# Local low-part subtraction for one more cross-memory weight strip, and a new route for the first half of the output columns

A Trainium2 kernel in raw Bass, reviewed for correctness before it was run.

## The reference

~~~python
import math
import jax, jax.numpy as jnp
from jax import lax
import numpy as np
import jax
import jax.numpy as jnp
D_MODEL = 1024
BATCH = 1
SEQ = 512
DEPTH = 1
CHUNK = 64
Q_BLOCK = 128
N_MEM = 256
MIX_WIDTH = D_MODEL
FOX_WIDTH = MIX_WIDTH // 2
HGRN_WIDTH = MIX_WIDTH - FOX_WIDTH
FOX_HEAD_DIM = 64
FOX_HEADS = FOX_WIDTH // FOX_HEAD_DIM
HGRN_KEY_DIM = 128
HGRN_HEADS = HGRN_WIDTH // HGRN_KEY_DIM
HGRN_VAL_DIM = HGRN_WIDTH // HGRN_HEADS
X_HEADS = 4
X_HEAD_DIM = D_MODEL // X_HEADS
D_FF = 4 * D_MODEL
EPS = 1e-6
SPLITS = (FOX_WIDTH, FOX_WIDTH, FOX_WIDTH, FOX_HEADS, HGRN_WIDTH, HGRN_WIDTH, HGRN_WIDTH, HGRN_WIDTH)
IN_COLS = sum(SPLITS)
def rmsnorm(x, g):
    xf = x.astype(jnp.float32)
    y = xf * lax.rsqrt(jnp.mean(xf * xf, axis=-1, keepdims=True) + EPS)
    return (y * g.astype(jnp.float32)).astype(x.dtype)
def fox_attention(q, k, v, log_f):
    b_, h_, s_, d_ = q.shape
    nb = s_ // Q_BLOCK
    scale = 1.0 / math.sqrt(d_)
    F = jnp.cumsum(log_f, axis=-1)
    qb = q.reshape(b_, h_, nb, Q_BLOCK, d_).transpose(2, 0, 1, 3, 4)
    Fb = F.reshape(b_, h_, nb, Q_BLOCK).transpose(2, 0, 1, 3)
    pos = jnp.arange(s_, dtype=jnp.int32).reshape(nb, Q_BLOCK)
    key_pos = jnp.arange(s_, dtype=jnp.int32)
    def block(args):
        qi, Fi, pi = args
        s = jnp.einsum('bhqd,bhkd->bhqk', qi, k).astype(jnp.float32) * scale
        s = s + Fi[..., None] - F[:, :, None, :]
        mask = pi[:, None] >= key_pos[None, :]
        s = jnp.where(mask, s, -jnp.inf)
        p = jax.nn.softmax(s, axis=-1)
        return jnp.einsum('bhqk,bhkd->bhqd', p.astype(v.dtype), v)
    out = lax.map(block, (qb, Fb, pos))
    return out.transpose(1, 2, 0, 3, 4).reshape(b_, h_, s_, d_)
def hgrn2_chunkwise(q, f_logit, i, lb):
    b_, s_, _ = q.shape
    n_c = s_ // CHUNK
    def heads(t, d):
        return t.astype(jnp.float32).reshape(b_, n_c, CHUNK, HGRN_HEADS, d).transpose(1, 0, 3, 2, 4)
    lbh = lb.astype(jnp.float32).reshape(HGRN_HEADS, 1, HGRN_KEY_DIM)
    f = lbh + (1.0 - lbh) * jax.nn.sigmoid(heads(f_logit, HGRN_KEY_DIM))
    kk = 1.0 - f
    g = jnp.log(f)
    qq = jax.nn.silu(heads(q, HGRN_KEY_DIM))
    ii = heads(i, HGRN_VAL_DIM)
    causal = jnp.tril(jnp.ones((CHUNK, CHUNK), dtype=bool))
    def step(state, inp):
        qc, kc, ic, gc = inp
        bcum = jnp.cumsum(gc, axis=2)
        diff = bcum[:, :, :, None, :] - bcum[:, :, None, :, :]
        decay = jnp.exp(jnp.where(causal[:, :, None], diff, -jnp.inf))
        attn = jnp.einsum('bhtd,bhsd,bhtsd->bhts', qc, kc, decay)
        intra = jnp.einsum('bhts,bhsv->bhtv', attn, ic)
        inter = jnp.einsum('bhtd,bhdv->bhtv', qc * jnp.exp(bcum), state)
        b_last = bcum[:, :, -1]
        k_dec = kc * jnp.exp(b_last[:, :, None, :] - bcum)
        new_state = jnp.exp(b_last)[..., None] * state + jnp.einsum('bhsd,bhsv->bhdv', k_dec, ic)
        return new_state, intra + inter
    s0 = jnp.zeros((b_, HGRN_HEADS, HGRN_KEY_DIM, HGRN_VAL_DIM), jnp.float32)
    _, outs = lax.scan(step, s0, (qq, kk, ii, g))
    return outs.transpose(1, 0, 3, 2, 4).reshape(b_, s_, HGRN_HEADS, HGRN_VAL_DIM)
def memory_cross_attention(h, mem_n, w_q, w_kv, w_o):
    b_, s_, _ = h.shape
    m_ = mem_n.shape[1]
    q = (h @ w_q).reshape(b_, s_, X_HEADS, X_HEAD_DIM)
    kv = mem_n @ w_kv
    k, v = jnp.split(kv, 2, axis=-1)
    k = k.reshape(b_, m_, X_HEADS, X_HEAD_DIM)
    v = v.reshape(b_, m_, X_HEADS, X_HEAD_DIM)
    s = jnp.einsum('bshd,bmhd->bhsm', q, k).astype(jnp.float32) / math.sqrt(X_HEAD_DIM)
    p = jax.nn.softmax(s, axis=-1)
    o = jnp.einsum('bhsm,bmhd->bshd', p.astype(v.dtype), v).reshape(b_, s_, D_MODEL)
    return o @ w_o
def first_inputs(seed: int = 0) -> dict:
    key = jax.random.key(seed)
    ks = jax.random.split(key, 20)
    nrm = lambda k, shape, s: jax.random.normal(k, shape, jnp.float32) * s
    gain = lambda k, shape: 1.0 + 0.02 * jax.random.normal(k, shape, jnp.float32)
    return {
        "x": nrm(ks[0], (BATCH, SEQ, D_MODEL), 1.0),
        "mem": nrm(ks[1], (BATCH, N_MEM, D_MODEL), 1.0),
        "norm_mix_g": gain(ks[2], (DEPTH, D_MODEL)),
        "w_in": nrm(ks[3], (DEPTH, D_MODEL, IN_COLS), D_MODEL ** -0.5),
        "fox_f_bias": 1.0 + 0.1 * jax.random.normal(ks[4], (DEPTH, FOX_HEADS), jnp.float32),
        "hgrn_lb_logits": nrm(ks[5], (DEPTH + 1, HGRN_WIDTH), 0.1),
        "hgrn_norm_g": gain(ks[6], (DEPTH, HGRN_VAL_DIM)),
        "w_out": nrm(ks[7], (DEPTH, MIX_WIDTH, D_MODEL), MIX_WIDTH ** -0.5),
        "norm_x_g": gain(ks[8], (DEPTH, D_MODEL)),
        "norm_mem_g": gain(ks[9], (DEPTH, D_MODEL)),
        "w_xq": nrm(ks[10], (DEPTH, D_MODEL, D_MODEL), D_MODEL ** -0.5),
        "w_xkv": nrm(ks[11], (DEPTH, D_MODEL, 2 * D_MODEL), D_MODEL ** -0.5),
        "w_xo": nrm(ks[12], (DEPTH, D_MODEL, D_MODEL), D_MODEL ** -0.5),
        "norm_ff_g": gain(ks[13], (DEPTH, D_MODEL)),
        "w1": nrm(ks[14], (DEPTH, D_MODEL, D_FF), D_MODEL ** -0.5),
        "w2": nrm(ks[15], (DEPTH, D_FF, D_MODEL), D_FF ** -0.5),
        "final_norm_g": gain(ks[16], (D_MODEL,)),
    }
def first_block(x, mem, norm_mix_g, w_in, fox_f_bias, hgrn_lb_logits, hgrn_norm_g, w_out,
              norm_x_g, norm_mem_g, w_xq, w_xkv, w_xo, norm_ff_g, w1, w2, final_norm_g):
    b_, s_, _ = x.shape
    lbs = jnp.cumsum(jax.nn.softmax(hgrn_lb_logits.astype(jnp.float32), axis=0), axis=0)
    split_idx = list(np.cumsum(SPLITS)[:-1])
    h = x
    for l in range(DEPTH):
        hn = rmsnorm(h, norm_mix_g[l])
        proj = hn @ w_in[l]
        fq, fk, fv, ff, gq, gf, gi, gg = jnp.split(proj, split_idx, axis=-1)
        to_heads = lambda t: t.reshape(b_, s_, FOX_HEADS, FOX_HEAD_DIM).transpose(0, 2, 1, 3)
        log_f = jax.nn.log_sigmoid((ff + fox_f_bias[l]).astype(jnp.float32)).transpose(0, 2, 1)
        fox_out = fox_attention(to_heads(fq), to_heads(fk), to_heads(fv), log_f)
        fox_out = fox_out.transpose(0, 2, 1, 3).reshape(b_, s_, FOX_WIDTH)
        rec = hgrn2_chunkwise(gq, gf, gi, lbs[l])
        rec = rmsnorm(rec, hgrn_norm_g[l]) * jax.nn.silu(
            gg.astype(jnp.float32).reshape(b_, s_, HGRN_HEADS, HGRN_VAL_DIM))
        rec = rec.reshape(b_, s_, HGRN_WIDTH).astype(h.dtype)
        h = h + jnp.concatenate([fox_out, rec], axis=-1) @ w_out[l]
        mem_n = rmsnorm(mem, norm_mem_g[l])
        h = h + memory_cross_attention(rmsnorm(h, norm_x_g[l]), mem_n, w_xq[l], w_xkv[l], w_xo[l])
        u = rmsnorm(h, norm_ff_g[l]) @ w1[l]
        h = h + jnp.square(jax.nn.relu(u)) @ w2[l]
    return rmsnorm(h, final_norm_g)
CONV_CH = D_MODEL
CONV_K = 31
D_INNER = 2 * D_MODEL
HEAD_DIM = 64
N_HEADS = D_INNER // HEAD_DIM
N_GROUPS = 8
HEADS_PER_GROUP = N_HEADS // N_GROUPS
D_STATE = 128
SSM_CONV_K = 4
XBC_CH = D_INNER + 2 * N_GROUPS * D_STATE
FFN_HIDDEN = ((8 * D_MODEL // 3 + 255) // 256) * 256
RMS_EPS = 1e-6
LN_EPS = 1e-5
OFF_Z = 2 * CONV_CH
OFF_XBC = OFF_Z + D_INNER
OFF_DT = OFF_XBC + XBC_CH
OFF_GATE = OFF_DT + N_HEADS
IN_COLS_2 = OFF_GATE + 2 * D_MODEL
def rms_norm(x, g):
    xf = x.astype(jnp.float32)
    y = xf * lax.rsqrt(jnp.mean(xf * xf, axis=-1, keepdims=True) + RMS_EPS)
    return (y * g.astype(jnp.float32)).astype(x.dtype)
def layer_norm(x, g, b):
    xf = x.astype(jnp.float32)
    mu = jnp.mean(xf, axis=-1, keepdims=True)
    xc = xf - mu
    y = xc * lax.rsqrt(jnp.mean(xc * xc, axis=-1, keepdims=True) + LN_EPS)
    return (y * g.astype(jnp.float32) + b.astype(jnp.float32)).astype(x.dtype)
def causal_depthwise_conv(u, w, b):
    k, ch = w.shape
    y = lax.conv_general_dilated(
        u, w[:, None, :], window_strides=(1,), padding=[(k - 1, 0)],
        dimension_numbers=("NWC", "WIO", "NWC"), feature_group_count=ch)
    return y + b
def conformer_conv_branch(u_glu, glu_b, dw_w, dw_b, ln_g, ln_b, pw_w, pw_b):
    u = u_glu + glu_b
    val, gt = jnp.split(u, 2, axis=-1)
    v = val * jax.nn.sigmoid(gt)
    v = causal_depthwise_conv(v, dw_w, dw_b)
    v = jax.nn.silu(layer_norm(v, ln_g, ln_b))
    return v @ pw_w + pw_b
def ssd_chunked(x, dt, a, b_mat, c_mat, d_skip):
    bsz, seqlen = x.shape[0], x.shape[1]
    nc = seqlen // CHUNK
    G, R = N_GROUPS, HEADS_PER_GROUP
    x = x.reshape(bsz, nc, CHUNK, G, R, HEAD_DIM)
    dt = dt.reshape(bsz, nc, CHUNK, G, R)
    b_mat = b_mat.reshape(bsz, nc, CHUNK, G, D_STATE)
    c_mat = c_mat.reshape(bsz, nc, CHUNK, G, D_STATE)
    a_dt = jnp.transpose(dt * a.reshape(G, R), (0, 3, 4, 1, 2))
    a_cs = jnp.cumsum(a_dt, axis=-1)
    xdt = x * dt[..., None]
    causal = jnp.tril(jnp.ones((CHUNK, CHUNK), dtype=bool))
    seg = a_cs[..., :, None] - a_cs[..., None, :]
    decay_in = jnp.exp(jnp.where(causal, seg, -jnp.inf))
    cb = jnp.einsum("bclgn,bcsgn->bgcls", c_mat, b_mat)
    y_diag = jnp.einsum("bgcls,bgrcls,bcsgrp->bclgrp", cb, decay_in, xdt)
    decay_to_end = jnp.exp(a_cs[..., -1:] - a_cs)
    chunk_states = jnp.einsum("bclgn,bgrcl,bclgrp->bcgrpn", b_mat, decay_to_end, xdt)
    chunk_decay = jnp.exp(a_cs[..., -1])
    def step(carry, inp):
        s_c, dec_c = inp
        return carry * dec_c[..., None, None] + s_c, carry
    init = jnp.zeros((bsz, G, R, HEAD_DIM, D_STATE), jnp.float32)
    _, prev = lax.scan(step, init, (jnp.moveaxis(chunk_states, 1, 0),
                                    jnp.moveaxis(chunk_decay, -1, 0)))
    prev = jnp.moveaxis(prev, 0, 1)
    y_off = jnp.einsum("bclgn,bcgrpn,bgrcl->bclgrp", c_mat, prev, jnp.exp(a_cs))
    y = y_diag + y_off + x * d_skip.reshape(G, R)[..., None]
    return y.reshape(bsz, seqlen, N_HEADS * HEAD_DIM)
def ssd_branch(z, xbc, dt_raw, conv_w, conv_b, dt_bias, a_log, d_skip, norm_g, out_w):
    f32 = jnp.float32
    bsz, seqlen = z.shape[0], z.shape[1]
    xbc = jax.nn.silu(causal_depthwise_conv(xbc, conv_w, conv_b))
    gn = N_GROUPS * D_STATE
    xs = xbc[..., :D_INNER]
    bm = xbc[..., D_INNER:D_INNER + gn]
    cm = xbc[..., D_INNER + gn:]
    dt = jax.nn.softplus(dt_raw.astype(f32) + dt_bias.astype(f32))
    a = -jnp.exp(a_log.astype(f32))
    y = ssd_chunked(xs.astype(f32).reshape(bsz, seqlen, N_HEADS, HEAD_DIM), dt, a,
                    bm.astype(f32).reshape(bsz, seqlen, N_GROUPS, D_STATE),
                    cm.astype(f32).reshape(bsz, seqlen, N_GROUPS, D_STATE),
                    d_skip.astype(f32))
    y = y * jax.nn.silu(z.astype(f32))
    yg = y.reshape(bsz, seqlen, N_GROUPS, D_INNER // N_GROUPS)
    yg = yg * lax.rsqrt(jnp.mean(yg * yg, axis=-1, keepdims=True) + RMS_EPS)
    y = (yg.reshape(bsz, seqlen, D_INNER) * norm_g.astype(f32)).astype(z.dtype)
    return y @ out_w
def second_inputs(seed: int = 0) -> dict:
    key = jax.random.key(seed)
    ks = jax.random.split(key, 24)
    f32 = jnp.float32
    def nrm(k, shape, scale):
        return jax.random.normal(k, shape, f32) * scale
    def gain(k, n):
        return 1.0 + 0.05 * jax.random.normal(k, (DEPTH, n), f32)
    u = jax.random.uniform(ks[13], (DEPTH, N_HEADS), f32)
    dt0 = jnp.exp(u * (math.log(0.1) - math.log(1e-3)) + math.log(1e-3))
    dt_bias = dt0 + jnp.log(-jnp.expm1(-dt0))
    a_log = jnp.log(jax.random.uniform(ks[14], (DEPTH, N_HEADS), f32, 1.0, 16.0))
    return {
        "x": nrm(ks[0], (BATCH, SEQ, D_MODEL), 1.0),
        "mix_pre_g": gain(ks[1], D_MODEL),
        "w_in": nrm(ks[2], (DEPTH, D_MODEL, IN_COLS_2), D_MODEL ** -0.5),
        "gate_b": nrm(ks[3], (DEPTH, 2 * D_MODEL), 0.02),
        "glu_b": nrm(ks[4], (DEPTH, 2 * CONV_CH), 0.02),
        "conv_dw_w": nrm(ks[5], (DEPTH, CONV_K, CONV_CH), CONV_K ** -0.5),
        "conv_dw_b": nrm(ks[6], (DEPTH, CONV_CH), 0.02),
        "conv_ln_g": gain(ks[7], CONV_CH),
        "conv_ln_b": nrm(ks[8], (DEPTH, CONV_CH), 0.02),
        "conv_pw_w": nrm(ks[9], (DEPTH, CONV_CH, D_MODEL), CONV_CH ** -0.5),
        "conv_pw_b": nrm(ks[10], (DEPTH, D_MODEL), 0.02),
        "ssm_conv_w": nrm(ks[11], (DEPTH, SSM_CONV_K, XBC_CH), SSM_CONV_K ** -0.5),
        "ssm_conv_b": nrm(ks[12], (DEPTH, XBC_CH), 0.02),
        "dt_bias": dt_bias,
        "a_log": a_log,
        "d_skip": 1.0 + 0.1 * jax.random.normal(ks[15], (DEPTH, N_HEADS), f32),
        "ssm_norm_g": gain(ks[16], D_INNER),
        "ssm_out_w": nrm(ks[17], (DEPTH, D_INNER, D_MODEL), D_INNER ** -0.5),
        "w_out": nrm(ks[18], (DEPTH, D_MODEL, D_MODEL), D_MODEL ** -0.5),
        "mix_post_g": gain(ks[19], D_MODEL),
        "ffn_pre_g": gain(ks[20], D_MODEL),
        "w_gate_up": nrm(ks[21], (DEPTH, D_MODEL, 2 * FFN_HIDDEN), D_MODEL ** -0.5),
        "w_down": nrm(ks[22], (DEPTH, FFN_HIDDEN, D_MODEL), FFN_HIDDEN ** -0.5),
        "ffn_post_g": gain(ks[23], D_MODEL),
    }
def second_block(x, mix_pre_g, w_in, gate_b, glu_b, conv_dw_w, conv_dw_b, conv_ln_g,
              conv_ln_b, conv_pw_w, conv_pw_b, ssm_conv_w, ssm_conv_b, dt_bias, a_log,
              d_skip, ssm_norm_g, ssm_out_w, w_out, mix_post_g, ffn_pre_g, w_gate_up,
              w_down, ffn_post_g):
    for i in range(DEPTH):
        h = rms_norm(x, mix_pre_g[i])
        proj = h @ w_in[i]
        u_glu = proj[..., :OFF_Z]
        z = proj[..., OFF_Z:OFF_XBC]
        xbc = proj[..., OFF_XBC:OFF_DT]
        dt_raw = proj[..., OFF_DT:OFF_GATE]
        gates = jax.nn.sigmoid(proj[..., OFF_GATE:] + gate_b[i])
        g_conv, g_ssm = jnp.split(gates, 2, axis=-1)
        conv_out = conformer_conv_branch(u_glu, glu_b[i], conv_dw_w[i], conv_dw_b[i],
                                         conv_ln_g[i], conv_ln_b[i], conv_pw_w[i],
                                         conv_pw_b[i])
        ssm_out = ssd_branch(z, xbc, dt_raw, ssm_conv_w[i], ssm_conv_b[i], dt_bias[i],
                             a_log[i], d_skip[i], ssm_norm_g[i], ssm_out_w[i])
        mixed = (g_conv * conv_out + g_ssm * ssm_out) @ w_out[i]
        x = x + rms_norm(mixed, mix_post_g[i])
        h = rms_norm(x, ffn_pre_g[i])
        gt, up = jnp.split(h @ w_gate_up[i], 2, axis=-1)
        f = (jax.nn.silu(gt) * up) @ w_down[i]
        x = x + rms_norm(f, ffn_post_g[i])
    return x
def setup_inputs(seed=0):
    out = dict(first_inputs(seed))
    for name, value in second_inputs(seed + 1).items():
        if name != "x":
            out[name + "_2"] = value
    return out
def reference(
    x, mem, norm_mix_g, w_in, fox_f_bias, hgrn_lb_logits, hgrn_norm_g, w_out, norm_x_g,
    norm_mem_g, w_xq, w_xkv, w_xo, norm_ff_g, w1, w2, final_norm_g, mix_pre_g_2, w_in_2,
    gate_b_2, glu_b_2, conv_dw_w_2, conv_dw_b_2, conv_ln_g_2, conv_ln_b_2, conv_pw_w_2,
    conv_pw_b_2, ssm_conv_w_2, ssm_conv_b_2, dt_bias_2, a_log_2, d_skip_2, ssm_norm_g_2,
    ssm_out_w_2, w_out_2, mix_post_g_2, ffn_pre_g_2, w_gate_up_2, w_down_2, ffn_post_g_2,
):
    x = first_block(
        x, mem, norm_mix_g, w_in, fox_f_bias, hgrn_lb_logits, hgrn_norm_g, w_out, norm_x_g,
        norm_mem_g, w_xq, w_xkv, w_xo, norm_ff_g, w1, w2, final_norm_g,
    )
    return second_block(
        x, mix_pre_g_2, w_in_2, gate_b_2, glu_b_2, conv_dw_w_2, conv_dw_b_2, conv_ln_g_2,
        conv_ln_b_2, conv_pw_w_2, conv_pw_b_2, ssm_conv_w_2, ssm_conv_b_2, dt_bias_2, a_log_2,
        d_skip_2, ssm_norm_g_2, ssm_out_w_2, w_out_2, mix_post_g_2, ffn_pre_g_2, w_gate_up_2,
        w_down_2, ffn_post_g_2,
    )
_drawn_inputs = setup_inputs
def setup_inputs(seed=0):
    import zlib
    import numpy as np
    out = dict(_drawn_inputs(seed))
    spreads = {}
    factors = {'hgrn_lb_logits': 7.492,
     'hgrn_norm_g': 4.696,
     'norm_x_g': 8.0,
     'norm_mem_g': 8.0,
     'gate_b_2': 8.0,
     'glu_b_2': 5.726,
     'conv_dw_b_2': 3.191,
     'conv_ln_b_2': 6.3,
     'conv_pw_b_2': 3.911,
     'ssm_conv_b_2': 2.914,
     'norm_ff_g': 8.0}
    for name, (base, spread) in spreads.items():
        noise = np.random.default_rng([zlib.crc32(name.encode()), seed]).standard_normal(out[name].shape)
        drawn = base * np.exp(spread * noise) if base else spread * noise
        out[name] = jnp.asarray(drawn.astype(out[name].dtype))
    for name, factor in factors.items():
        out[name] = (out[name] * factor).astype(out[name].dtype)
    return out
~~~

## The kernel before

This version passed the check below.

Parts that the change does not touch are left out, as marked.

~~~python
from contextlib import ExitStack
import concourse.bass as bass
from concourse import mybir
import numpy as np
P = 128
S = 512
D = 1024
KT = D // P
TT = S // P
NMEM = 256
MT = NMEM // P
EPS = 1e-6
LN_EPS = 1e-5
EPS_AT = {EPS: 0, LN_EPS: 1, EPS * EPS: 2}
NEG = -1.0e30
HG = 4
LEVELS = 8
FH = 8
FD = 64
XH = 4
XD = 256
FF1 = 4096
CONV_K = 31
SK = 4
GROUPS = 8
HPG = 4
NSH = GROUPS * HPG
# ... lines 28 to 30 left out
STRIP = KT * P
# ... lines 32 to 36 left out
ALU = mybir.AluOpType
ACT = mybir.ActivationFunctionType
AX_X = mybir.AxisListType.X
def stream():
# ... lines 41 to 46 left out
    add("fox", [(name, t) for t in range(HG) for name in ("fv", "fq", "fk", "gg")])
    add("mem", [("memk", t) for t in range(KT)] + [("memv", t) for t in range(KT)])
    add("w_out", [("w_out", t) for t in range(KT)])
    add("xq", [("xq", t) for t in range(KT)])
    add("xo", [("xo", t) for t in range(KT)])
    add("ffn1", [x for c in range(FF1 // D) for x in
                 [("w1", KT * c + t) for t in range(KT)] + [("w2", t, c) for t in range(KT)]])
# ... lines 54 to 73 left out
AT, STREAM = stream()
NS = len(STREAM)
NS_FULL = AT["down2"]
VEC = [("mix_g", 8), ("mem_g", 8), ("x_g", 8), ("ff_g", 8), ("final_g", 8), ("pre_g", 8), ("ffn_g", 8),
# ... lines 78 to 83 left out
    _n += _c
NVEC = _n
CONST = [("ones", P), ("ident", P), ("tri", P), ("neg", P), ("lev", LEVELS * P), ("reset", S), ("eps", 3)]
COFF, _n = {}, 0
for _name, _c in CONST:
    COFF[_name] = _n
    _n += _c
NCONST = _n
def constants():
    c = np.zeros((P, NCONST), np.float32)
    r = np.arange(P)
    c[:, COFF["ones"]:COFF["ones"] + P] = 1.0
    c[:, COFF["ident"]:COFF["ident"] + P] = np.eye(P)
    c[:, COFF["tri"]:COFF["tri"] + P] = r[None, :] >= r[:, None]
    c[:, COFF["neg"]:COFF["neg"] + P] = np.where(r[None, :] > r[:, None], NEG, 0.0)
    for level in range(LEVELS):
        if level == 0:
            m = r[:, None] == r[None, :]
        else:
            h = 1 << (level - 1)
            m = (r[:, None] // (2 * h) == r[None, :] // (2 * h)) & (r[:, None] % (2 * h) < h) & (r[None, :] % (2 * h) >= h)
            m = m | m.T
        c[:, COFF["lev"] + level * P:COFF["lev"] + (level + 1) * P] = m
    c[:, COFF["eps"]:COFF["eps"] + 3] = [[EPS, LN_EPS, EPS * EPS]]
    c[:, COFF["reset"]:COFF["reset"] + S] = (np.arange(S) % P != 0)[None, :]
    return c
ARENA = 15616
LAST_BLOCK = 2
def val(c, i, per):
    return c if i is None else i * per + c
STEPS = 12
FILLS = [[3] * 8 + [2] * 4, [3] * 8 + [2] * 4, [3] * 8 + [2] * 4, [4] * 8 + [0] * 4]
MEM_LEAD = {9: 2, 10: 4, 11: 8}
MEM_FILLS = [9, 10] * 6
FV_TURN = [5, 5, 5, 5]
def strips_done(fills, lead=0):
    done, k = {-1: list(range(lead // KT))}, lead
    for s, n in enumerate(fills):
        done[s] = list(range(k // KT, (k + n) // KT))
        k += n
    return done
FOX_DONE = strips_done([n for f in FILLS for n in f])
MEM_DONE = strips_done(MEM_FILLS, sum(MEM_LEAD.values()))
DIRECT = list(range(4)) + [AT["mem"] + m for m in range(0, 2 * KT, 2)]
SPREAD_FIRST = [(g, k) for g in range(1, GROUPS) for k in (2, 5) if (g, k) not in ((5, 5), (6, 2))]
LOCAL = [AT["xo"] + n for n in range(4, 8)] + [AT["gu0"] + n for n in range(4, 7)]
BY_PE = 5
HALVED, HALF = 3, S // 2
SUBBED = sorted(DIRECT + LOCAL)
def staged_before(j):
    return j - sum(d < j for d in DIRECT)
def lows(j):
    return sum(n % 4 == j % 4 for n in range(j + 1) if n not in SUBBED)
def direct_turn(j):
    return sum(d % 4 == j % 4 for d in DIRECT if d <= j)
def block_kernel(nc, xT, memT, weights, weights6, vectors, consts, scratch, spill, outT):
    with ExitStack() as ctx:
        def sb(name, shape, dt=F32):
            return ctx.enter_context(nc.sbuf_tensor(name, shape, dt))
        sems = {}
        def sem(name):
            if name not in sems:
                sems[name] = ctx.enter_context(nc.semaphore(name))
            return sems[name]
        sb("below_h", [P, 96])
        h = sb("h", [P, KT * S])
        XA = (sb("XAh", [P, KT * S], F32R), sb("XAl", [P, KT * S], F32R))
        NRAW = 2
        raw = [sb(f"raw{s}", [P, STRIP]) for s in range(NRAW)]
        wh = [sb(f"wh{s}", [P, STRIP], F32R) for s in range(4)]
        with ExitStack() as low_views:
            wl = [low_views.enter_context(nc.sbuf_tensor(f"wl{s}", [P, STRIP], F32R)) for s in range(4)]
        wraw = [sb(f"wraw{s}", [P, STRIP]) for s in range(4)]
        vec = sb("vec", [P, NVEC])
        cst = sb("cst", [P, NCONST])
        sb("after_cst", [P, 40])
        ident_bf = sb("ident_bf", [P, P], BF16)
        neg_bf = sb("neg_bf", [P, P], BF16)
        rstd = sb("rstd", [P, S])
        ssum = sb("ssum", [P, S])
        std = sb("std", [P, S])
        sq = sb("sq", [P, 2, S])
        xt = sb("xt", [P, 2, S])
        small = sb("small", [P, 256])
        with nc.sbuf_tensor("arena_r", [P, ARENA], F32R) as arena_r:
            pass
        arena = sb("arena", [P, ARENA])
        with nc.sbuf_tensor("XBh", [P, KT * S], F32R) as xbh, nc.sbuf_tensor("XBl", [P, KT * S], F32R) as xbl:
            XB = (xbh, xbl)
        early = sb("early", [P, 2 * KT * S])
        def carve(base, at, *shape):
            n = int(np.prod(shape))
            a = base[:, at[0]:at[0] + n]
            at[0] += n
# ... lines 178 to 183 left out
        bank = [ctx.enter_context(nc.psum_tensor(f"bank{s}", [P, S], F32)) for s in range(4)]
        work = [ctx.enter_context(nc.psum_tensor(f"work{s}", [P, S], F32)) for s in range(4)]
# ... lines 186 to 223 left out
        VW = S + CONV_K - 1
# ... lines 225 to 239 left out
        at = [r5]
        acc = carve(arena, at, KT * S)
        mu, rs2 = carve(arena, at, S), carve(arena, at, S)
        def cv(t):
# ... lines 244 to 251 left out
        raw_ready = [sem(f"raw_ready{s}") for s in range(NRAW)]
        raw_free, strip_done = [sem(f"raw_free{s}") for s in range(NRAW)], sem("strip_done")
        w_lo = [sem(f"w_lo{s}") for s in range(4)]
        w_in, w_rounded, w_sub = {s: sem(f"w_in{s}") for s in range(4)}, sem("w_rounded"), sem("w_sub")
# ... lines 256 to 260 left out
        HI = {n: KT * k for k, n in enumerate(["in", "mem", "w_out", "xo", "pre", "conv", "mix", "ffn"])}
        XN, SQN, NORM = {}, {}, {}
        nx = nsq = nn = 0
        for name, tiles, sqs, norms in [
            ("in", KT, KT, 1), ("mem", KT, 0, 1), ("rec", 4, 0, 0), ("fox", 4, 0, 0), ("w_out", KT, KT, 1),
            ("xattn", KT, 0, 0), ("xo", KT, KT, 1), ("hid", 4 * KT, 0, 0), ("final", 0, KT, 1),
            ("pre", KT, 0, 1), ("y0", KT, 0, 0), ("y1", KT, 0, 0), ("conv", KT, KT, 2),
            ("mix", KT, 0, 0), ("post", 0, KT, 1), ("ffn", KT, KT, 1),
# ... lines 269 to 272 left out
        uses, used = {}, [0] * 4
        def wait_full(eng, key):
            b, n = uses[key]
            eng.wait_ge(wk_done[b], n + 1)
            return work[b]
        def free(ins, key):
            ins.then_inc(wk_free[uses[key][0]], 1)
        def wait_read(eng, key):
            b, n = uses[key]
            eng.wait_ge(wk_free[b], n + 1)
        block = ctx.enter_context(nc.Block())
        @block.tensor
        def _(pe):
            mm, turn = nc.tensor.matmul, nc.tensor.transpose
            def low_ready(j, i=None, per=4):
                if j in SUBBED:
                    pe.wait_ge(w_sub, SUBBED.index(j) + 1)
                else:
                    pe.wait_ge(w_lo[j % 4], val(16 * lows(j), i, 4 * per))
            def strip(j, X, kts=range(KT), xn=None, i=None, per=4, w=S):
# ... lines 293 to 296 left out
                for n, k in enumerate(kts):
# ... lines 298 to 302 left out
                    last = mm(bank[s][:, 0:w], lo, tile(X[0], k, w), start=False, stop=(n == len(kts) - 1))
                last.then_inc(strip_done, 1)
            def strip_part(j, X, kts, first=False, last=False, xn=None):
                b = j % 4
# ... lines 307 to 316 left out
                if last:
                    ins.then_inc(strip_done, 1)
            def strips_abreast(j, count, X, xn):
                for n in range(j, j + count):
                    low_ready(n)
                    pe.wait_ge(bank_free[n % 4], n // 4)
                for k in range(KT):
                    pe.wait_ge(x_ready, xn[k] + 1)
                    for s in [n % 4 for n in range(j, j + count)]:
# ... lines 326 to 329 left out
                        if k == KT - 1:
                            last.then_inc(strip_done, 1)
            def tiles_from(name, n=KT):
                return [XN[name] + k for k in range(n)]
            def work_bank(key, b):
                uses[key] = (b, used[b])
                if used[b]:
                    pe.wait_ge(wk_free[b], used[b])
# ... lines 338 to 356 left out
            def norm_spread(k, n, b=2):
# ... lines 358 to 361 left out
                last.then_inc(wk_done[b], 1)
            def turn_tile(key, b, src, n=TT):
                w = work_bank(key, b)
                for c in range(n):
                    last = turn(w[:, c * P:(c + 1) * P], src[:, c * P:(c + 1) * P], ident)
# ... lines 367 to 370 left out
            def thin_strip(j):
# ... lines 372 to 374 left out
                for k in range(KT):
                    for part in range(2):
                        last = mm(bank[s][:, :], wh[s][:, k * P:(k + 1) * P], tile(XA[part], k),
                                  start=(k + part == 0), stop=(k + part == KT))
                last.then_inc(strip_done, 1)
            for n in range(3 * HG + 1):
                if STREAM[n][0] == "ff":
# ... lines 382 to 390 left out
            def fill(name, n, xn=None, w=S):
                for _ in range(n):
# ... lines 393 to 405 left out
                    if k == KT - 1:
                        last.then_inc(strip_done, 1)
            def level(t, l):
                w = work_bank(("level", t, l), 2 + l % 2)
# ... lines 410 to 582 left out
            for k in (KT - 2, KT - 1):
                for n in range(4):
                    strip_part(xo + n, XB, (k,), last=(k == KT - 1), xn=xn)
            for n in range(4, KT):
                strip(xo + n, XB)
            for u in range(KT):
                strip(AT["ffn1"] + u, XA, xn=tiles_from("xo") if u == 0 else None)
                if u == 0:
                    norm(NORM["xo"])
            for u in range(KT):
                strip(AT["ffn1"] + KT + u, XB, xn=tiles_from("hid") if u == 0 else None)
# ... lines 594 to 711 left out
            for c, nt in enumerate(CHUNK2):
                if c == 0:
                    strips_abreast(AT["gu0"], 3, XA, tiles_from("ffn"))
                    strip_part(AT["gu0"] + 3, XA, range(2), first=True)
                    norm_cols(NORM["ffn"])
                    strip_part(AT["gu0"] + 3, XA, range(2, 5))
                    norm_spread(NORM["ffn"], 4)
                    strip_part(AT["gu0"] + 3, XA, range(5, KT), last=True)
                    for n in range(4, 2 * nt):
                        strip(AT["gu0"] + n, XA)
                else:
                    with pe.Fori(0, nt // 2) as i:
# ... lines 724 to 727 left out
            def half_strip(j, part, amid=None):
                b, t0 = j % 4, part * HALF
                if part == 0:
                    low_ready(j)
                pe.wait_ge(bank_free[b], j // 4 + part)
                out = bank[b][:, t0:t0 + HALF]
                for k in range(CHUNK2[2]):
                    hi, lo = wh[b][:, k * P:(k + 1) * P], wl[b][:, k * P:(k + 1) * P]
                    mm(out, hi, tile(XB[0], k)[:, t0:t0 + HALF], start=(k == 0), stop=False)
                    mm(out, hi, tile(XB[1], k)[:, t0:t0 + HALF], start=False, stop=False)
                    last = mm(out, lo, tile(XB[0], k)[:, t0:t0 + HALF], start=False, stop=(k == CHUNK2[2] - 1))
                    if k == 3 and amid:
                        amid()
                last.then_inc(strip_done if part else sem("half_done"), 1)
            def half_norm(part, between=None):
                w, t0 = work_bank(("norm", NORM["ffpost"] + part), 3), part * HALF
                done = SQN["ffpost"] + KT + part * HALVED
                pe.wait_ge(ssum_rdy, NORM["ffpost"] + part + 1)
# ... lines 746 to 761 left out
            for part in range(2):
                for n in range(KT - HALVED, KT):
                    amid = {(1, KT - 3): lambda: half_norm(0), (1, KT - 2): lambda: half_spread(0)}.get((part, n))
                    half_strip(AT["down2"] + n, part, amid)
            sums = [work[0], work[1], bank[0], bank[1], bank[2]]
            def old_residual(n):
                if n > 1:
                    pe.wait_ge(bank_free[n - 2], sum(j % 4 == n - 2 for j in [*range(NS), *range(NS - HALVED, NS)]))
                elif used[n]:
                    pe.wait_ge(wk_free[n], used[n])
                mm(sums[n][:, 0:HALF], ident, tile(h, n)[:, HALF:], start=True, stop=False)
            half_norm(1, between=lambda: old_residual(0))
            old_residual(1)
            half_spread(1)
            for n in range(BY_PE):
                if n > 1:
                    old_residual(n)
                pe.wait_ge(sem("out_x"), n + 1)
                mm(sums[n][:, 0:HALF], ident, tile(acc, n)[:, HALF:], start=False, stop=True).then_inc(sem("out_sum"), 1)
        @block.sync
        def _(sp):
            def load_first(j):
                sp.dma_start(wraw[j][:, :], weights[j]).then_inc(w_in[j], 16)
            def load_input(q):
                sp.dma_start(h[:, q * 2 * S:(q + 1) * 2 * S], xT[:, q * 2 * S:(q + 1) * 2 * S])\
                    .then_inc(sem(f"h_in{q}"), 16)
            sp.dma_start(vec[:, :], vectors).then_inc(sem("vec_loaded"), 16)
            load_first(0)
            load_input(0)
            load_input(1)
            load_first(1)
            load_input(2)
            load_input(3)
            load_first(2)
            sp.dma_start(cst[:, :], consts).then_inc(loaded, 16)
            load_first(3)
            def load(j):
                a = staged_before(j)
                if a > 1:
                    sp.wait_ge(raw_free[a % 2], a // 2)
                w = weights[j] if j < NS_FULL else weights6[j - NS_FULL]
                sp.dma_start(raw[a % 2][:, 0:w.shape[1]], w).then_inc(raw_ready[a % 2], 16)
            def load_direct(j):
                sp.wait_ge(strip_done, j - 3)
                sp.dma_start(wraw[j % 4][:, :], weights[j]).then_inc(w_in[j % 4], 16)
            first = AT["xq"] + 1
            n = 4
            for d in DIRECT[4:]:
                while n <= min(d + 3, AT["w_out"]):
                    if n not in DIRECT:
                        load(n)
                    n += 1
                load_direct(d)
            for j in range(n, first):
                load(j)
            a = staged_before(first)
            with sp.Fori(0, (NS_FULL - first) // 2) as i:
                for u in range(2):
                    sp.wait_ge(raw_free[u], i + a // 2)
                    sp.dma_start(raw[u][:, :], weights[bass.ds(i * 2 + (first + u), 1), :, :].rearrange("a p n -> (a p) n"))\
                        .then_inc(raw_ready[u], 16)
            for j in range(NS_FULL, NS):
                load(j)
            def store(n):
                sp.dma_start(outT[:, n * S + HALF:(n + 1) * S], tile(h, n)[:, HALF:]).then_inc(sem("stored"), 16)
            for n in (0, 1, 2, 5, 3, 6, 4, 7):
                if n < BY_PE:
                    sp.wait_ge(sem("result_pe"), n + 1)
                else:
                    sp.wait_ge(sem("result"), n - BY_PE + 1)
                store(n)
            sp.wait_ge(sem("stored"), 16 * KT)
            sp.wait_ge(sem("half_stored"), 32)
        @block.gpsimd
        def _(pool):
            def low(j):
                w = weights[j] if j < NS_FULL else weights6[j - NS_FULL]
                a = staged_before(j)
                pool.wait_ge(raw_free[a % 2], a // 2 + 1)
                pool.dma_start(wl[j % 4][:, 0:w.shape[1]], w, accum_op=ALU.add).then_inc(w_lo[j % 4], 16)
            for j in range(NS):
                if j not in SUBBED:
                    low(j)
            def halves(a, q):
                return a[:, :].rearrange("p (n s) -> p n s", s=S)[:, 4 * q:4 * q + 4, 0:HALF]
            for q in range(2):
                pool.wait_ge(sem("half_x"), 4 * q + 4)
                pool.dma_start(halves(h, q), halves(acc, q), accum_op=ALU.add).then_inc(sem("half_sum"), 16)
            for q in range(2):
                pool.wait_ge(sem("half_sum"), 32)
                pool.dma_start(halves(outT, q), halves(h, q)).then_inc(sem("half_stored"), 16)
        @block.scalar
        def _(act):
            act_ = nc.scalar.activation
            ROUND_AT = {(AT["mem"] - 1 if d == AT["mem"] + 2 else d - 2): d for d in DIRECT[4:]}
            def high(j, i=None, per=4):
                a = staged_before(j)
                act.wait_ge(raw_ready[a % 2], val(16 * (a // 2 + 1), i, 8 * per))
                if j in LOCAL:
                    act_(wh[j % 4][:, :], raw[a % 2][:, :], ACT.Copy).then_inc(w_rounded, 1)
                    return
                act_(wh[j % 4][:, :], raw[a % 2][:, :], ACT.Copy)
                act_(wl[j % 4][:, :], raw[a % 2][:, :], ACT.Copy, scale=-1.0).then_inc(raw_free[a % 2], 1)
            def round_direct(j):
                act.wait_ge(w_in[j % 4], 16 * direct_turn(j))
                act_(wh[j % 4][:, :], wraw[j % 4][:, :], ACT.Copy).then_inc(w_rounded, 1)
            def step(j, i=None, per=4, last=False):
                if j + 4 < NS and not last and j + 4 not in DIRECT:
                    act.wait_ge(strip_done, val(j + 1, i, per))
                    high(j + 4, i, per)
                if j in ROUND_AT:
                    round_direct(ROUND_AT[j])
            def square(src, t, k, w=S):
                act.wait_ge(h_upd, k + 1)
                act_(sq[:, t % 2, 0:w], src, ACT.Square).then_inc(sq_done, 1)
            def high_tile(src, g, t, k, w=S):
                act.wait_ge(h_upd, k + 1)
                act_(tile(XA[0], t, w), src, ACT.Identity, scale=g).then_inc(hi_done, 1)
                act_(sq[:, t % 2, 0:w], src, ACT.Square).then_inc(sq_done, 1)
            def root(k, b=3, scale=1.0 / D, eps=EPS, dst=std, w=S):
                ps = wait_full(act, ("norm", k))
                free(act_(dst[:, 0:w], ps[:, 0:w], ACT.Sqrt, bias=eps_ap(eps), scale=scale), ("norm", k))
            def root_cols(k, eps=EPS):
                ps = wait_full(act, ("norm", k))
                free(act_(s_nr, ps[:, 0:TT], ACT.Sqrt, bias=eps_ap(eps), scale=1.0 / D), ("norm", k))
            def root_table():
                act_(s_tmp[:, 24:25], s_tmp[:, 24:25], ACT.Sqrt)
            def eps_ap(e):
                return cst[:, COFF["eps"] + EPS_AT[e]:COFF["eps"] + EPS_AT[e] + 1]
            def in_high(t):
                if t % 2 == 0:
                    act.wait_ge(sem(f"h_in{t // 2}"), 16)
                act_(tile(XA[0], t), tile(h, t), ACT.Identity, scale=V("mix_g", t)).then_inc(hi_done, 1)
            act.wait_ge(sem("warm"), 1)
            act_(s_tmp[:, 24:25], s_tmp[:, 24:25], ACT.Identity)
            act.wait_ge(sem("vec_loaded"), 16)
# ... lines 898 to 987 left out
            def mem_high(n):
                if n == 0:
                    act.wait_ge(strip_done, AT["mem"])
                act_(tile(XA[0], n, NMEM), mem_in[n], ACT.Identity, scale=V("mem_g", n)).then_inc(hi_done, 1)
            def fox_refill(t, s):
# ... lines 993 to 1044 left out
            for s in range(STEPS):
                if s % 3:
                    fox_first(HG - 1, s)
                for m in MEM_DONE[s - 1]:
                    step(AT["mem"] + m)
                if s % 3 == 0:
                    fox_first(HG - 1, s)
                if s == 0:
                    root(NORM["mem"], dst=memrstd, w=NMEM)
                    act.drain()
                    act_(s_hn, s_hn, ACT.Sqrt, bias=eps_ap(EPS), scale=1.0 / P)
# ... lines 1056 to 1067 left out
            for m in MEM_DONE[STEPS - 1]:
                step(AT["mem"] + m)
            for m in MEM_DONE[STEPS - 1]:
                mem_turned(m - KT)
# ... lines 1072 to 1091 left out
            for n in range(KT):
                step(AT["xo"] + n)
                high_tile(tile(h, n), V("ff_g", n), n, SQN["xo"] + n)
            root(NORM["xo"])
            act.wait_ge(sem("gq_in"), 1)
            act_(s_gq, s_tmp[:, 8:16], ACT.Sqrt)
# ... lines 1098 to 1127 left out
            for n in range(2 * KT):
# ... lines 1129 to 1131 left out
                if n % 2:
                    if t > 1:
                        act.wait_ge(sem("glu_v"), t - 1)
                    act.wait_ge(strip_done, j + 1)
                    act_(sq[:, t % 2, :], bank[j % 4][:, :], ACT.Sigmoid, bias=V("glu_b", KT + t))
                    act.drain().then_inc(bank_free[j % 4], 1)
# ... lines 1138 to 1147 left out
            def group_in(g, k):
                j = AT["ssd", g, k]
                late = (g, k) in SPREAD_FIRST
                if not late:
                    step(j)
                act.wait_ge(strip_done, j + 1)
                ps = bank[j % 4]
                if k < 4:
# ... lines 1156 to 1205 left out
            def gate(name, col, t, after=None, refill=True):
                j = AT[name] + t
                if refill:
                    step(j)
                act.wait_ge(strip_done, j + 1)
                if after:
                    act.wait_ge(*after)
# ... lines 1213 to 1215 left out
            for g in range(-1, GROUPS):
                for k in range(6):
# ... lines 1218 to 1224 left out
                    if g + 1 < GROUPS:
                        group_in(g + 1, k)
                        for t in OUT0_AT.get((g + 1, k), []):
                            j = AT["out0", t]
                            step(j)
                            act.wait_ge(strip_done, j + 1)
                            if t:
                                act.wait_ge(sem("out0"), 16 * t)
# ... lines 1233 to 1254 left out
            act.wait_ge(sem("out0"), 16 * KT)
            act.dma_start(acc.rearrange("p (a b) -> p a b", a=KT), spill).then_inc(sem("acc_in"), 16)
            gate("gssm", KT, 6)
            group_root(GROUPS - 1)
# ... lines 1259 to 1273 left out
            for t in range(KT):
                if t % 4 == 0:
                    step(AT["gconv"] + t // 4)
                act.wait_ge(strip_done, AT["ssmout1"] + KT)
                act_(tile(XB[0], t), cv(t), ACT.Copy)
                act.drain().then_inc(hi_done, 1)
# ... lines 1280 to 1282 left out
            for t in range(KT):
                step(AT["pw"] + t)
                act.wait_ge(sem("mixed"), t + 1)
                act_(tile(XA[0], t), tile(acc, t), ACT.Copy).then_inc(hi_done, 1)
            for n in range(KT):
                j = AT["w_out2"] + n
                if n == KT - 1:
                    root_table()
                if n < KT - 1:
                    step(j)
                act.wait_ge(strip_done, j + 1)
                if n == 0:
                    act.wait_ge(x_ready, XN["mix"] + KT)
# ... lines 1296 to 1301 left out
            for n in range(KT):
                act.wait_ge(h_upd, SQN["ffn"] + n + 1)
                act_(tile(XA[0], n), tile(h, n), ACT.Identity, scale=V("ffn_g", n)).then_inc(hi_done, 1)
                act_(tile(acc, n), tile(h, n), ACT.Square).then_inc(sq_done, 1)
            for n in range(2):
                step(AT["gu0"] + n)
# ... lines 1308 to 1330 left out
            def half_square(n, part):
                cols = slice(part * HALF, (part + 1) * HALF)
                act.wait_ge(h_upd, SQN["ffpost"] + n + part * HALVED + 1)
                act_(sq[:, n % 2, cols], tile(acc, n)[:, cols], ACT.Square).then_inc(sq_done, 1)
            def half_root(part):
                ps = wait_full(act, ("norm", NORM["ffpost"] + part))
# ... lines 1337 to 1352 left out
        def _(dve):
            TTop, STT, TS = nc.vector.tensor_tensor, nc.vector.scalar_tensor_tensor, nc.vector.tensor_scalar
            copy = nc.vector.tensor_copy
            def taken(j, i=None, per=4):
                dve.wait_ge(strip_done, val(j + 1, i, per))
                return bank[j % 4]
            def leave(ins, j):
                ins.then_inc(bank_free[j % 4], 1)
            def sub_direct(j):
                if j in DIRECT:
                    dve.wait_ge(w_rounded, SUBBED.index(j) + 1)
                    TTop(wl[j % 4][:, :], wraw[j % 4][:, :], wh[j % 4][:, :].bitcast(F32), ALU.subtract).then_inc(w_sub, 1)
            def sub_local(j):
                if j in LOCAL:
                    a = staged_before(j)
                    dve.wait_ge(w_rounded, SUBBED.index(j) + 1)
                    TTop(wl[j % 4][:, :], raw[a % 2][:, :], wh[j % 4][:, :].bitcast(F32), ALU.subtract).then_inc(w_sub, 1)
                    dve.drain().then_inc(raw_free[a % 2], 1)
# ... lines 1371 to 1521 left out
            def nearest(t, l):
                half = 1 << (l - 1)
                def halves(a, k):
                    return a.rearrange("p (n c) -> p n c", c=2 * half)[:, :, k * half:(k + 1) * half]
                def later(a, odd):
# ... lines 1527 to 1530 left out
                e, z = hE[:, l % 2, :], hZ[:, l % 2, :]
                TTop(halves(z, 0), halves(tile(hkk, t), 0), halves(e, 0), ALU.mult)
                for odd in range(2):
                    TTop(later(z, 1 - odd), later(tile(hqq, t), odd), later(e, odd), ALU.mult)
# ... lines 1535 to 1556 left out
            def mem_low(n):
                dve.wait_ge(hi_done, HI["mem"] + n + 1)
                STT(tile(XA[1], n, NMEM), mem_in[n], V("mem_g", n), tile(XA[0], n, NMEM).bitcast(F32), ALU.mult, ALU.subtract)\
                    .then_inc(x_ready, 1)
# ... lines 1561 to 1621 left out
            for t in range(HG):
# ... lines 1623 to 1653 left out
                if 0 < t < HG - 1:
                    fox_normalise(t - 1, 2)
                fox_strips(t, 8)
                fox_strips(t, 9)
                if t == HG - 1:
                    sub_direct(AT["mem"])
                    for n in range(2):
                        mem_low(n)
                ps = wait_full(dve, ("pt", t))
                free(above_diagonal(t, 1, ps[:, 0:2 * P]), ("pt", t))
                ps = wait_full(dve, ("hs", t))
                copy(hS[:, 0, :], ps[:, 0:P])
                dve.drain()
                STT(hS[:, 1, :], hS[:, 0, :], s_eb[:, 1:2], ps[:, P:2 * P], ALU.mult, ALU.add)
                dve.drain()
                free(STT(hS[:, 2, :], hS[:, 1, :], s_eb[:, 2:3], ps[:, 2 * P:3 * P], ALU.mult, ALU.add), ("hs", t))
                dve.drain().then_inc(sem("h_s"), 1)
                if t + 1 < HG:
                    distance(t + 1, 1)
                if t:
                    fox_logits(t - 1, TT - 1)
                if t == HG - 1:
                    for n in range(2, KT):
                        mem_low(n)
                fox_strips(t, 10)
                if t:
                    fox_normalise(t - 1, TT - 1)
                fox_strips(t, 11)
            sub_direct(AT["mem"] + 2)
            for n in range(4, KT):
                mem_sum(n)
            dve.drain().then_inc(ssum_rdy, 1)
            def mem_in_strip(n):
                j = AT["mem"] + n
                ps = taken(j)
                if n < KT:
                    leave(TTop(memk[:, n * NMEM:(n + 1) * NMEM], ps[:, 0:NMEM], memrstd, ALU.mult), j)
                else:
                    t = n - KT
                    if t >= 2:
                        dve.wait_ge(wk_done[2 + t % 2], uses[("mv", t - 2)][1] + 1)
                    leave(TTop(xt[:, t % 2, 0:NMEM], ps[:, 0:NMEM], memrstd, ALU.mult), j)
                    dve.drain().then_inc(sem("mv_raw"), 1)
                if n > 0:
                    sub_direct(j + 2)
            def normalise(n, a, u, done):
                nc.vector.reciprocal(s_ri[:, u % 4:u % 4 + 1], s_rs[:, u % 4:u % 4 + 1])
                dve.drain()
                TS(a[:, u % 4, 0:n], a[:, u % 4, 0:n], s_ri[:, u % 4:u % 4 + 1], None, ALU.mult)
                dve.drain().then_inc(done, 1)
            def split_work(key, k):
                ps = wait_full(dve, key)
                copy(tile(XB[0], k), ps[:, :])
                dve.drain()
                free(TTop(tile(XB[1], k), ps[:, :], tile(XB[0], k).bitcast(F32), ALU.subtract), key)
                dve.drain().then_inc(x_ready, 1)
            def fox_split(p):
                dve.wait_ge(sem("f_o"), TT * (p + 1))
                split(tile(fq, p), XB, p)
            for s in range(STEPS):
                if s == 0:
                    wait_read(dve, ("norm", NORM["mem"]))
                    nc.vector.reciprocal(memrstd, memrstd)
                    dve.drain()
                    fox_strips(HG, 0)
                if s == 1:
                    head_recip()
                for m in MEM_DONE[s - 1]:
                    mem_in_strip(m)
                if s % 3 == 1:
                    fox_logits(HG - 1, s // 3)
                elif s % 3 == 2:
                    fox_normalise(HG - 1, s // 3)
                if 3 <= s < 3 + HG:
                    out_norm(s - 3)
                    split(tile(hb, s - 3), XB, 1 + s)
                elif s >= 7 and s < 10:
                    fox_split(s - 7)
            for m in MEM_DONE[STEPS - 1]:
                mem_in_strip(m)
            fox_split(HG - 1)
            for n in range(KT):
                residual(n, "w_out", AT["w_out"] + n, "x_g")
                if n == 3:
                    wait_read(dve, ("mv", KT - 1))
                    copy(memvh, memv)
                    dve.drain()
                    TTop(memvl, memv, memvh.bitcast(F32), ALU.subtract)
                    dve.drain().then_inc(sem("memv_split"), 1)
            invert(NORM["w_out"], rstd)
            def queries(n):
# ... lines 1745 to 1760 left out
            for u in range(XH * TT):
# ... lines 1762 to 1764 left out
                if u > TT and u % 4 in (1, 2):
                    k = (u - 5) // 4 * 2 + u % 4 - 1
                    split_work(("xo", k), k)
                wait_read(dve, ("xs", u))
                normalise(NMEM, xP, u, sem("x_p"))
# ... lines 1770 to 1772 left out
            for k in (KT - 2, KT - 1):
                split_work(("xo", k), k)
            TTop(s_tmp[:, 0:8], V("final_g", 0, KT), V("final_g", 0, KT), ALU.mult)
            TTop(s_gg, V("final_g", 0, KT), V("pre_g", 0, KT), ALU.mult)
# ... lines 1777 to 1780 left out
            for n in range(KT):
                residual(n, "xo", AT["xo"] + n, "ff_g")
                sub_local(AT["xo"] + n + 4 if n < 4 else 0)
            invert(NORM["xo"], rstd)
            def hidden(j, u, i):
                ps = taken(j, i, 16)
# ... lines 1787 to 1944 left out
            def group_out(g):
# ... lines 1946 to 1951 left out
                if g == 4:
                    dve.wait_ge(strip_done, AT["out0", KT - 1] + 1)
                for q in range(2):
                    copy(tile(XB[0], 2 * (g % 4) + q), zs2[:, g % 2, q, :])
# ... lines 1956 to 2038 left out
            def mix_low(n):
                dve.wait_ge(hi_done, HI["mix"] + n + 1)
                TTop(tile(XA[1], n), tile(acc, n), tile(XA[0], n).bitcast(F32), ALU.subtract).then_inc(x_ready, 1)
            for n in range(KT):
                j = AT["pw"] + n
# ... lines 2044 to 2138 left out
            def half_taken(n, part):
# ... lines 2140 to 2145 left out
                dve.drain().then_inc(h_upd, 1)
            def half_sum(n, part):
                cols = slice(part * HALF, (part + 1) * HALF)
                dve.wait_ge(sq_done, SQN["ffpost"] + n + part * HALVED + 1)
# ... lines 2150 to 2232 left out
def kernel(**inputs):
# ... lines 2234 to 2237 left out
    for name, a in lay_out(inputs).items():
        arrays[f"in_{name}"] = a
        args.append(nc.dram_tensor(f"in_{name}", a.shape, mybir.dt.from_np(a.dtype), kind="ExternalInput").ap())
    args.append(nc.dram_tensor("scratch", (NSH, S), F32, kind="Internal").ap())
    args.append(nc.dram_tensor("spill", (P, KT, S), F32, kind="Internal").ap())
    args.append(nc.dram_tensor("out_0", (P, KT * S), F32, kind="ExternalOutput").ap())
# ... lines 2244 to 2248 left out
~~~

## The change

One memory-projection strip, `AT["mem"] + 5`, stops using the accumulating DMA for its low part. VectorE now subtracts the rounded strip from the staged raw strip, and `SUBBED` is re-sorted to follow the order in which strips are rounded and subtracted. At the end, the old residual for the first half of each output tile goes to `outT` early from the sync queue. GpSimd then adds `acc` to it directly in DRAM, so the final path has one DMA step per group instead of an add into `h` followed by a store.

~~~diff
--- before.py
+++ after.py
@@ -125,12 +125,12 @@
 FOX_DONE = strips_done([n for f in FILLS for n in f])
 MEM_DONE = strips_done(MEM_FILLS, sum(MEM_LEAD.values()))
 DIRECT = list(range(4)) + [AT["mem"] + m for m in range(0, 2 * KT, 2)]
 SPREAD_FIRST = [(g, k) for g in range(1, GROUPS) for k in (2, 5) if (g, k) not in ((5, 5), (6, 2))]
-LOCAL = [AT["xo"] + n for n in range(4, 8)] + [AT["gu0"] + n for n in range(4, 7)]
+LOCAL = [AT["mem"] + 5] + [AT["xo"] + n for n in range(4, 8)] + [AT["gu0"] + n for n in range(4, 7)]
 BY_PE = 5
 HALVED, HALF = 3, S // 2
-SUBBED = sorted(DIRECT + LOCAL)
+SUBBED = sorted(DIRECT + LOCAL, key=lambda j: j - 4 if j in LOCAL else j - 1.5)
 def staged_before(j):
     return j - sum(d < j for d in DIRECT)
 def lows(j):
     return sum(n % 4 == j % 4 for n in range(j + 1) if n not in SUBBED)
@@ -821,8 +821,12 @@
                     sp.dma_start(raw[u][:, :], weights[bass.ds(i * 2 + (first + u), 1), :, :].rearrange("a p n -> (a p) n"))\
                         .then_inc(raw_ready[u], 16)
             for j in range(NS_FULL, NS):
                 load(j)
+            sp.wait_ge(strip_done, AT["down2"])
+            for q in range(2):
+                old = [a[:, :].rearrange("p (n s) -> p n s", s=S)[:, 4 * q:4 * q + 4, 0:HALF] for a in (outT, h)]
+                sp.dma_start(old[0], old[1]).then_inc(sem("half_old"), 16)
             def store(n):
                 sp.dma_start(outT[:, n * S + HALF:(n + 1) * S], tile(h, n)[:, HALF:]).then_inc(sem("stored"), 16)
             for n in (0, 1, 2, 5, 3, 6, 4, 7):
                 if n < BY_PE:
@@ -845,12 +849,10 @@
             def halves(a, q):
                 return a[:, :].rearrange("p (n s) -> p n s", s=S)[:, 4 * q:4 * q + 4, 0:HALF]
             for q in range(2):
                 pool.wait_ge(sem("half_x"), 4 * q + 4)
-                pool.dma_start(halves(h, q), halves(acc, q), accum_op=ALU.add).then_inc(sem("half_sum"), 16)
-            for q in range(2):
-                pool.wait_ge(sem("half_sum"), 32)
-                pool.dma_start(halves(outT, q), halves(h, q)).then_inc(sem("half_stored"), 16)
+                pool.wait_ge(sem("half_old"), 16 * q + 16)
+                pool.dma_start(halves(outT, q), halves(acc, q), accum_op=ALU.add).then_inc(sem("half_stored"), 16)
         @block.scalar
         def _(act):
             act_ = nc.scalar.activation
             ROUND_AT = {(AT["mem"] - 1 if d == AT["mem"] + 2 else d - 2): d for d in DIRECT[4:]}
@@ -1695,8 +1697,10 @@
                     leave(TTop(xt[:, t % 2, 0:NMEM], ps[:, 0:NMEM], memrstd, ALU.mult), j)
                     dve.drain().then_inc(sem("mv_raw"), 1)
                 if n > 0:
                     sub_direct(j + 2)
+                if n == 1:
+                    sub_local(j + 4)
             def normalise(n, a, u, done):
                 nc.vector.reciprocal(s_ri[:, u % 4:u % 4 + 1], s_rs[:, u % 4:u % 4 + 1])
                 dve.drain()
                 TS(a[:, u % 4, 0:n], a[:, u % 4, 0:n], s_ri[:, u % 4:u % 4 + 1], None, ALU.mult)
~~~

## The check

The check is the build for the chip, then a run in the instruction-level simulator with its race detector on. The run must end, and the outputs must be finite and agree with the reference within bounds. The ways it can end:

A. it passes
B. a data race: two accesses to the same memory (SBUF, PSUM or DRAM) that nothing orders, a PSUM bank conflict among them
C. a semaphore race: a wait that different increments can meet, or an increment or clear that is not ordered with a wait and can change what the wait sees
D. deadlock or hang: instructions wait on each other for ever, whether the build finds the cycle, the simulator stops, or the run times out
E. NaN or inf turns up in an output or on the way
F. wrong values: finite, but they differ from the reference by more than the check allows
G. a read of memory that was never written or still holds another tile's data, or an access out of bounds
H. the build refuses the kernel: no space, an operand or instruction that the hardware rules do not allow, or a check of the builder such as low-precision accumulation
I. the chip stops the program with an error

## The review, before the run

Let M = `AT["mem"]`. The left-out stream lines appear to put M at 29, and that value is used below.

**Order of `w_rounded` and `w_sub`.** The new sort keys give 0..3, 29, 31, 34, 33, 35, and so on.
- ScalarE rounds in that order. `step(M-2)` rounds 29, `step(M-1)` rounds 31, `step(M+1)` runs `high(34)`, and `step(M+2)` rounds 33.
- VectorE subtracts 29 and 31 before the step loop, 34 in `mem_in_strip(1)`, and 33 in `mem_in_strip(2)`.
- Each semaphore has one incrementing engine, and the indices match. Strip 34 waits for 7 and strip 33 for 8. Safe.

**Deadlock.** `sub_local(34)` sits before `fox_logits(HG - 1, 0)` at s=1. It waits for ScalarE's `step(M+1)`, which follows `fox_first(HG - 1, 1)`.
- `fox_first` is not shown, so this was compared with s=7. There `mem_in_strip(8)` already waits for `round_direct(M+10)`, behind `fox_first(HG - 1, 7)` and ahead of `fox_logits(HG - 1, 2)`.
- That older shape passed, so a cycle here is unlikely.
- Sync issues `load(34)` before `load_direct(31)`. `load(38)` waits for `raw_free[1] >= 14`, which VectorE now supplies at s=1. No cycle found.

**Buffers of strip 34.** `wl[2]` and `wh[2]` were last read by strip 30.
- ScalarE waits `strip_done >= 31` before writing `wh[2]`. VectorE's `taken(30)` waits for the same count before writing `wl[2]`.
- `raw[1]` (a = 27) is read by both engines. It is freed after `dve.drain()`, as for the existing `LOCAL` strips.
- The `raw_free[1]` increments 13 (ScalarE, 30), 14 (VectorE, 34) and 15 (ScalarE, 38) are chained through `strip_done` and `raw_ready`.
- `lows()` and the pool loop both skip `SUBBED`, so the `w_lo[2]` counts still agree. Strip 38 expects 8 DMAs.

**Old residual to `outT`.** `strip_done >= AT["down2"]` orders the reads of `h` after its last update, because the gate/up strips depend on that `h` through `XA`.
- The add into the first halves of `h` is gone. The remaining final stores read only `h[:, HALF:]`.
- The 3-D views equal the earlier `halves`, all in fp32. The accumulating DMA stays on GpSimd, and a DRAM destination is a supported place for one.
- The arithmetic is still h + acc. `half_stored` still reaches 32 before the end.

**`half_old`.** This place deserves the least trust. Sync issues two DMAs back to back with nothing between them:

`sp.dma_start(old[0], old[1]).then_inc(sem("half_old"), 16)`

Both increment one semaphore. Pool then takes a partial count, `pool.wait_ge(sem("half_old"), 16 * q + 16)`.
- At q=0 it waits for 16 of an eventual 32. DMA 0 may contribute 10 and DMA 1 may contribute 6, or DMA 1 may supply all 16.
- So the wait can pass while group 0's old values are still being written to `outT`. The accumulate then reads and rewrites those bytes.
- The Trainium skill's page "DMA: Bandwidth & Descriptors" says that the engines of a DMA finish independently, that completion is not FIFO per issuer, and that two in-flight DMAs on one semaphore can satisfy the earlier count too soon.
- `half_x` and `strip_done` say nothing about either DMA's completion. At q=1 the wait for 32 is sound.

The visible earlier code avoids this shape. `h_in{q}` has one semaphore per load, `raw_ready{s}` and `w_lo{s}` have one per slot, `out0` is waited on between transfers, and the removed `half_sum` was awaited at its full 32 for both q. `stored` and `half_stored` are awaited only at full counts.

The old stores will probably have landed long before `half_x`, so values would likely come out right. A race detector should still object to a wait that two unordered increments can meet. The remaining path to a pass is a detector that treats DMAs of one queue as completing in order.

Chances: A 0.19, B 0.07, C 0.66, D 0.04, E 0.005, F 0.015, G 0.005, H 0.01, I 0.005.

Forecast: C

## The result

The version failed with a semaphore race.

~~~text
SemaphoreRace: Pool (I-9530) waits for semaphore $165 half_old >= 16, which can be met by SP (I-8918) (incremented it to 16) and also by SP (I-8919) (incremented it to 32): on hardware the wait may pass after either.
~~~

## The repair

A later version passed the same check. Against the failing version:

~~~diff
--- before.py
+++ after.py
@@ -844,19 +844,19 @@
                 pool.wait_ge(raw_free[a % 2], a // 2 + 1)
                 pool.dma_start(wl[j % 4][:, 0:w.shape[1]], w, accum_op=ALU.add).then_inc(w_lo[j % 4], 16)
             for j in range(NS):
                 if j not in SUBBED:
                     low(j)
             def halves(a, q):
                 return a[:, :].rearrange("p (n s) -> p n s", s=S)[:, 4 * q:4 * q + 4, 0:HALF]
             for q in range(2):
                 pool.wait_ge(sem("half_x"), 4 * q + 4)
-                pool.wait_ge(sem("half_old"), 16 * q + 16)
+                pool.wait_ge(sem("half_old"), 32)
                 pool.dma_start(halves(outT, q), halves(acc, q), accum_op=ALU.add).then_inc(sem("half_stored"), 16)
         @block.scalar
         def _(act):
             act_ = nc.scalar.activation
             ROUND_AT = {(AT["mem"] - 1 if d == AT["mem"] + 2 else d - 2): d for d in DIRECT[4:]}
             def high(j, i=None, per=4):
                 a = staged_before(j)
                 act.wait_ge(raw_ready[a % 2], val(16 * (a // 2 + 1), i, 8 * per))
                 if j in LOCAL:
~~~

## Why

The fault lies in two pieces of the new output route, taken together.

On the sync queue, one loop issues two DMAs and nothing waits between them:

`sp.dma_start(old[0], old[1]).then_inc(sem("half_old"), 16)`

With q=0 and q=1, `half_old` receives 16 + 16 = 32, and no other visible line increments it. On GpSimd, the consumer asks for a running count:

`pool.wait_ge(sem("half_old"), 16 * q + 16)`

For q=0 that is 16 and for q=1 it is 32. The second value needs both transfers whole, so only one meaning is possible. The first value needs just half the total, and either transfer can supply it. The intended reading, "the store of tiles 0 to 3 has landed", holds only if the q=0 DMA finishes before the q=1 DMA adds anything. Being issued first on the same queue does not ensure that.

This is what the tool reports. Pool's wait for `half_old >= 16` is the q=0 wait, because the q=1 wait asks for 32. The two SP instructions are the two trips of the loop: the message gives the first the increment to 16 and the second the increment to 32. Nothing orders their increments of `half_old` for this wait, so "on hardware the wait may pass after either".

No other wait in the shown code closes the gap. `strip_done >= AT["down2"]` delays the issue of both stores but does not tell which has landed. `half_x`, whose increments are in parts left out, appears by its name and use to count the readiness of `acc`, not the stores into `outT`. If the wait passed with part of its 16 supplied by the second store, the accumulating DMA on the first group of `outT` could overlap the plain store of the same bytes.

The repair changes one line, to `pool.wait_ge(sem("half_old"), 32)` for both trips. Each DMA gives exactly 16, so 32 can be reached only when both are complete. That cures the fault and does not merely silence the check: each accumulation now starts after every old value has landed. The price is that the first group also waits for the second group's store. One semaphore per group, as `h_in{q}` has for the input loads, would keep the finer order (not run).

The rest of the change has nothing to do with the failure. The repair leaves in place the extra `LOCAL` strip, the new sort key of `SUBBED`, `sub_local(j + 4)`, the early store from sync and the accumulation straight into `outT`, and that version passed.

The run does not show that any byte of `outT` came out wrong, nor that the two stores ever finished out of order in the simulator. The report concerns what the wait allows.

## On a chip

It could do harm: the Trainium skill's page "DMA: Bandwidth & Descriptors" says that two DMAs in flight on one semaphore can satisfy the earlier count too soon, and that a plain write landing between an accumulate's read and its write is lost, so the first half-columns of some tiles could miss either the old residual or the added `acc`. How likely that is here is not shown, since the stores are issued at `strip_done >= AT["down2"]` and the accumulation also waits for `half_x`.

## The review in hindsight

The forecast was right, and so was the place. The deciding step was to ask what the value 16 proves when the semaphore can reach 32: "At q=0 it waits for 16 of an eventual 32. DMA 0 may contribute 10 and DMA 1 may contribute 6, or DMA 1 may supply all 16."

Two further steps firmed it up. The review noted that `half_x` and `strip_done` do not stand for completion of either store, which shut out a hidden ordering. It also compared the new wait with the kernel's habits, including the removed `half_sum`, which was awaited at 32 for both trips. The repair returns to that full count.

The review left one door open, "a detector that treats DMAs of one queue as completing in order". The tool's message closes it, since both increments come from SP and are still treated as alternatives.

The strip and semaphore counts for `AT["mem"] + 5` rested on an inferred M = 29. The repaired version keeps that part and passes, so nothing there misled the forecast.

## What to carry to other kernels

When several DMAs increment one semaphore and nothing between them waits for the earlier one to complete, then of the counts of that semaphore only the full sum shows that a particular transfer has landed. A wait for 16 of an eventual 32 can be met by either one, even when both come from the same queue. In a change that splits a transfer into groups, with nothing between them that waits for the earlier one to complete, and lets a consumer start on the first, check that each partial wait has a semaphore of its own, or raise the wait to the full count.
